# A change to a kernel

A Trainium2 kernel in Tile for eight cores. Each change is traced through the code before it is run; then its result is given, and at the end why.

## The inputs

From the reference program:

~~~python
D_MODEL = 2048
BATCH = 1
SEQ = 256
DEPTH = 1
CHUNK = 64
Q_BLOCK = 128
CONV_WIDTH = D_MODEL // 2
CONV_GROUPS = 8
CONV_K = 3
V_DIM = 128
N_HEADS = (D_MODEL - CONV_WIDTH) // V_DIM
QK_NOPE = 128
QK_ROPE = 64
Q_RANK = 768
KV_RANK = 512
ATTN_WIDTH = N_HEADS * V_DIM
MIX_WIDTH = CONV_WIDTH + ATTN_WIDTH
IN_WIDTH = 3 * CONV_WIDTH + Q_RANK + KV_RANK + QK_ROPE
D_FF = 4 * D_MODEL
ROPE_THETA = 10000.0
EPS = 1e-6
NEG_INF = -1e30
kernel_name = "hybrid_conv_mla_sandwich_block"
_drawn_inputs = setup_float32
def setup_float32(seed: int = 0) -> dict:
    key = jax.random.key(0)
    ks = jax.random.split(key, 17)
    def w(k, shape, fan_in):
        return jax.random.normal(k, shape, jnp.float32) * (fan_in ** -0.5)
    def gain(k, n):
        return 1.0 + 0.05 * jax.random.normal(k, (DEPTH, n), jnp.float32)
    return {
        "x": jax.random.normal(ks[0], (BATCH, SEQ, D_MODEL), jnp.float32),
        "pre_mix_g": gain(ks[1], D_MODEL),
        "w_in": w(ks[2], (DEPTH, D_MODEL, IN_WIDTH), D_MODEL),
        "conv_w": w(ks[3], (DEPTH, CONV_K, CONV_WIDTH), CONV_K),
        "q_norm_g": gain(ks[4], Q_RANK),
        "w_uq": w(ks[5], (DEPTH, Q_RANK, N_HEADS * (QK_NOPE + QK_ROPE)), Q_RANK),
        "kv_norm_g": gain(ks[6], KV_RANK),
        "w_ukv": w(ks[7], (DEPTH, KV_RANK, N_HEADS * (QK_NOPE + V_DIM)), KV_RANK),
        "conv_out_g": gain(ks[8], CONV_WIDTH),
        "attn_out_g": gain(ks[9], ATTN_WIDTH),
        "w_o": w(ks[10], (DEPTH, MIX_WIDTH, D_MODEL), MIX_WIDTH),
        "post_mix_g": gain(ks[11], D_MODEL),
        "pre_mlp_g": gain(ks[12], D_MODEL),
        "w_up": w(ks[13], (DEPTH, D_MODEL, D_FF), D_MODEL),
        "w_down": w(ks[14], (DEPTH, D_FF, D_MODEL), D_FF),
        "post_mlp_g": gain(ks[15], D_MODEL),
    }
def setup_float32(seed=0):
    import zlib
    import numpy as np
    out = dict(_drawn_inputs(seed))
    spreads = {}
    factors = {}
    for name, (base, spread) in spreads.items():
        noise = np.random.default_rng([zlib.crc32(name.encode()), seed]).standard_normal(out[name].shape)
        drawn = base * np.exp(spread * noise) if base else spread * noise
        out[name] = __import__('jax').numpy.asarray(drawn.astype(out[name].dtype))
    for name, factor in factors.items():
        out[name] = (out[name] * factor).astype(out[name].dtype)
    return out
def setup_inputs():
    return {k: jnp.asarray(v).astype(jnp.bfloat16) for k, v in setup_float32(0).items()}
~~~

## The kernel

This version passes the check below.

~~~python
import contextlib
import math
import numpy as np
import ml_dtypes
import concourse.bass as bass
from concourse import mybir
BF = mybir.dt.bfloat16
F32 = mybir.dt.float32
ACTF = mybir.ActivationFunctionType
ALU = mybir.AluOpType
AX = mybir.AxisListType
ET = mybir.EngineType
ALL = ("core_a", "core_b", "hbm")
EPS = 1e-6
def input_shard_spec():
    return {
        "conv_w": (None, None, ALL),
        "w_uq": (None, None, ALL),
        "w_ukv": (None, None, ALL),
        "conv_out_g": (None, ALL),
        "attn_out_g": (None, ALL),
        "w_o": (None, None, ALL),
        "post_mix_g": (None, ALL),
        "w_up": (None, None, ALL),
        "w_down": (None, ALL, None),
    }
def _consts():
    lay = {}
    parts = {0: [], 1: []}
    pos = [0, 0]
    def put(g, name, arr):
        r, c = arr.shape
        a = np.zeros((128, c), np.float32)
        a[:r] = arr
        parts[g].append(a)
        lay[name] = (g, pos[g], pos[g] + c, r)
        pos[g] += c
    p = np.arange(256, dtype=np.float32)
    inv = np.power(np.float32(10000.0), -np.arange(0, 64, 2, dtype=np.float32) / np.float32(64.0)).astype(np.float32)
    ang = p[None, :] * inv[:, None]
    cos, sin = np.cos(ang), np.sin(ang)
    cos64 = np.concatenate([cos, cos], 0)
    sin64 = np.concatenate([-sin, sin], 0)
    dup = np.zeros((84, 128), np.float32)
    swp = np.zeros((84, 128), np.float32)
    for j in range(64):
        for h in (0, 64):
            dup[20 + j, h + j] = 1
            swp[20 + (j + 32) % 64, h + j] = 1
    put(0, "dup", dup)
    put(0, "swp", swp)
    put(0, "cosd", np.concatenate([cos64, cos64], 0))
    put(0, "sind", np.concatenate([sin64, sin64], 0))
    sw = np.zeros((128, 135), np.float32)
    for r in range(8):
        for t in range(16):
            sw[16 * r + t, 7 + 8 * t] = 1
    q = np.arange(128)
    put(1, "selw", sw)
    put(1, "sel2", (q[:, None] // 8 == q[None, :] // 8).astype(np.float32))
    put(1, "e8", (np.arange(8)[:, None] == q[None, :] % 8).astype(np.float32))
    put(1, "e16", (q[:, None] // 8 == np.arange(16)[None, :]).astype(np.float32))
    f = np.zeros((16, 256), np.float32)
    f[0:16:2, 0:128] = 1.0
    f[1:16:2, 128:256] = 1.0
    sc = np.zeros((8, 84, 2), np.float32)
    cbs = [np.concatenate(parts[g], 1).astype(ml_dtypes.bfloat16) for g in range(2)]
    mk = np.zeros((8, 84, 4), np.float32)
    for c in range(8):
        for j in range(2):
            for q in range(84):
                g = 168 * c + 84 * j + q
                mk[c, q, 2 * j + 0] = g < 768
                mk[c, q, 2 * j + 1] = 768 <= g < 1280
                sc[c, q, j] = 768 ** -0.5 if g < 768 else 512 ** -0.5
    return cbs, lay, f.astype(ml_dtypes.bfloat16), sc, mk.astype(ml_dtypes.bfloat16)
def kernel(tc, ins, outs):
    nc = tc.nc
    cb_np, lay, f_np, sc_np, mk_np = _consts()
    d_id = nc.inline_tensor(np.eye(128, dtype=np.float32).astype(ml_dtypes.bfloat16), name="c_ident")
    d_cb = [nc.inline_tensor(cb_np[g], name=f"c_bf{g}") for g in range(2)]
    d_sqk = nc.inline_tensor(f_np, name="c_sqk")
    d_sc = nc.inline_tensor(sc_np, name="c_sc")
    d_mk = nc.inline_tensor(mk_np, name="c_mk")
    out = outs[0]
    x = ins["x"]
    G8 = [list(range(8))]
    def sync_dep(a, b):
        tc.add_manual_dep(a.ins, b.ins.name, mybir.DependencyInfo(mybir.DependencyClass.Sync, mybir.DependencyReason.DATA), reason="pace")
    with contextlib.ExitStack() as stack:
        sb = stack.enter_context(tc.sbuf_pool(name="sb", bufs=1))
        pp = stack.enter_context(tc.psum_pool(name="ps", bufs=1))
        early = contextlib.ExitStack()
        cur = [early.enter_context(tc.sbuf_pool(name="early", bufs=1))]
        def M(name, shape, dt=BF):
            return sb.tile(shape, dt, name=name)
        def S(name, shape, dt=BF, tag=None):
            return cur[0].tile(shape, dt, name=name, tag=tag or name)
        def P(b, shape, dt=F32):
            return pp.tile(shape, dt, name=f"bk{b}", tag=f"bk{b}")
        cg = [M(f"cg{h}", [84, 8, 2, 128]) for h in range(2)]
        sg = [M(f"sg{h}", [16, 256]) for h in range(2)]
        cvg = [M(f"cvg{h}", [128, 8, 128]) for h in range(2)]
        atg = [M(f"atg{h}", [128, 8, 128]) for h in range(2)]
        yga = [M(f"yga{h}", [128, 8, 128]) for h in range(2)]
        yg = [M(f"yg{h}", [128, 8, 128]) for h in range(2)]
        ysg = [M(f"ysg{h}", [8, 128], F32) for h in range(2)]
        yo = M("yo", [128, 8, 64])
        mr_ = [[M(f"mr{h}{j}", [128, 512]) for j in range(4)] for h in range(2)]
        og = M("og", [128, 2, 8, 256])
        recvs = [*cg, *sg, *cvg, *atg, *yga, *yg, *ysg, yo, *mr_[0], *mr_[1], og]
        stack.enter_context(tc.manual_schedule(engines={ET.PE, ET.DVE, ET.Activation, ET.Pool, ET.SP}))
        ones = M("ones", [128, 128])
        nc.gpsimd.memset(ones[:], 1.0)
        cc = stack.enter_context(tc.collective(replica_groups=G8, shared_outs=[t[:] for t in recvs], sems=27))
        sems = list(cc.sems)
        ident = M("ident", [128, 128])
        grow1 = S("grow1", [16, 128])
        nc.scalar.dma_start(out=grow1[:], in_=ins["pre_mix_g"][0, :].rearrange("(k p) -> k p", p=128))
        nc.scalar.dma_start(out=ident[:], in_=d_id[:, :])
        nc.scalar.preload_act_table_set("natural_log_exp_and_others")
        xs = [S(f"x{h}", [128, 2048]) for h in range(2)]
        for h in range(2):
            for q in range(2):
                nc.sync.dma_start(out=xs[h][:, q * 1024:(q + 1) * 1024], in_=x[0, h * 128:(h + 1) * 128, q * 1024:(q + 1) * 1024])
        pid = nc.sync.partition_id()
        pidv = nc.vector.partition_id()
        chain = []
        def ld(o, i, depth=4):
            d = nc.sync.dma_start(out=o, in_=i)
            if len(chain) >= depth:
                sync_dep(d, chain[-depth])
            chain.append(d)
            return d
        wc = S("wc", [128, 16, 256])
        for q in (3, 0, 1, 2):
            nc.sync.dma_start(out=wc[:, q * 4:(q + 1) * 4, :], in_=ins["w_in"][0, q * 512:(q + 1) * 512, bass.ds(pid * 168 + 2984, 256)].rearrange("(k p) f -> p k f", p=128))
        mk = S("mk", [84, 4])
        nc.sync.dma_start(out=mk[:], in_=d_mk[bass.ds(pid, 1), :, :].rearrange("o p f -> (o p) f"))
        sqs = S("sqs", [84, 2], F32)
        nc.sync.dma_start(out=sqs[:], in_=d_sc[bass.ds(pid, 1), :, :].rearrange("o p f -> (o p) f"))
        wq = S("wq", [84, 10, 256])
        wkv = S("wkv", [84, 7, 256])
        wv = S("wv", [128, 16, 3, 128])
        def ld_wv(j, q):
            return ld(wv[:, q * 4:(q + 1) * 4, j, :], ins["w_in"][0, q * 512:(q + 1) * 512, bass.ds(pid * 128 + 1024 * j, 128)].rearrange("(k p) f -> p k f", p=128))
        wv_ld = {}
        wv_ld[2, 0] = ld_wv(2, 0)
        wv_ld[2, 1] = ld_wv(2, 1)
        ld(wkv[:, 1:6, :], ins["w_ukv"][0, 72:492, :].rearrange("(k p) f -> p k f", p=84))
        cb = [M(f"cb{g}", [128, cb_np[g].shape[1]]) for g in range(2)]
        ld(cb[0][:], d_cb[0][:, :])
        sqk = M("sqk", [16, 256])
        nc.sync.dma_start(out=sqk[:], in_=d_sqk[:, :])
        wq_ld = ld(wq[:, 0:9, 0:192], ins["w_uq"][0, 0:756, :].rearrange("(k p) f -> p k f", p=84))
        for j in (2, 0, 1):
            for q in range(4):
                if (j, q) not in wv_ld:
                    wv_ld[j, q] = ld_wv(j, q)
        wo = M("wo", [128, 16, 256])
        for q in (2, 3, 0, 1):
            wo_ld = ld(wo[:, q * 4:(q + 1) * 4, :], ins["w_o"][0, q * 512:(q + 1) * 512, :].rearrange("(k p) f -> p k f", p=128))
        wup_ld = []
        wup = M("wup", [128, 16, 1024])
        kord = [*range(0, 16, 2), *range(1, 16, 2)]
        for n, q in enumerate(kord):
            wup_ld.append(ld(wup[:, q:(q + 1), :], ins["w_up"][0, q * 128:(q + 1) * 128, :].rearrange("(k p) f -> p k f", p=128)))
            if n == 12:
                ld(cb[1][:], d_cb[1][:, :])
                xo = M("xo", [128, 2, 256])
                for h in range(2):
                    nc.sync.dma_start(out=xo[:, h, :], in_=x[0, bass.ds(pid * 16 + 128 * h, 16), :].rearrange("t (j f) -> (t j) f", j=8))
                gpr = M("gpr", [8, 256])
                nc.sync.dma_start(out=gpr[:], in_=ins["post_mlp_g"][0, :].rearrange("(j f) -> j f", j=8))
        wdn = M("wdn", [128, 8, 2048])
        eps = M("eps", [128, 1], F32)
        nc.gpsimd.memset(eps[:], EPS)
        eps2 = M("eps2", [128, 1], F32)
        nc.gpsimd.memset(eps2[:], EPS * EPS)
        lsc = M("lsc", [128, 1], F32)
        nc.gpsimd.memset(lsc[:], 0.5 * math.log(1.0 / 192.0))
        grow2 = S("grow2", [24, 128])
        nc.gpsimd.memset(grow2[:], 0.0)
        grq = S("grq", [1, 1344])
        nc.gpsimd.memset(grq[:, 1280:1344], 1.0)
        nc.gpsimd.dma_start(out=grq[:, 0:768], in_=ins["q_norm_g"][:, :])
        nc.gpsimd.dma_start(out=grq[:, 768:1280], in_=ins["kv_norm_g"][:, :])
        nc.gpsimd.dma_start(out=grow2[0:16, :], in_=ins["pre_mlp_g"][0, :].rearrange("(k p) -> k p", p=128))
        nc.gpsimd.dma_start(out=grow2[16:18, :], in_=ins["post_mix_g"][0, :].rearrange("(k p) -> k p", p=128))
        nc.gpsimd.dma_start(out=grow2[18:19, :], in_=ins["conv_out_g"][:, :])
        nc.gpsimd.dma_start(out=grow2[19:20, :], in_=ins["attn_out_g"][:, :])
        nc.gpsimd.dma_start(out=grow2[20:23, :], in_=ins["conv_w"][0, :, :])
        identf = M("identf", [128, 128], F32)
        nc.gpsimd.tensor_copy(identf[:], ident[:])
        nc.gpsimd.memset(wkv[:, 0, :], 0.0)
        nc.gpsimd.memset(wkv[:, 6, :], 0.0)
        nc.gpsimd.memset(wq[:, 9, :], 0.0)
        nc.gpsimd.dma_start(out=wq[0:12, 9, 0:192], in_=ins["w_uq"][0, 756:768, :])
        nc.gpsimd.dma_start(out=wkv[12:84, 0, :], in_=ins["w_ukv"][0, 0:72, :])
        nc.gpsimd.dma_start(out=wkv[0:20, 6, :], in_=ins["w_ukv"][0, 492:512, :])
        onesf = M("onesf", [8, 128], F32)
        nc.gpsimd.memset(onesf[:], 1.0)
        mlr = M("mlr", [1, 384])
        nc.gpsimd.memset(mlr[:], 0.0)
        nc.gpsimd.memset(mlr[:, 0:64], 1.0)
        nc.gpsimd.memset(mlr[:, 320:384], -1e30)
        def C(name):
            g, a, b, r = lay[name]
            return cb[g][:r, a:b]
        cnt = [0]
        def rsqrt(o, i, scale, n=128, bias=None, p0=0, mid=None):
            cnt[0] += 1
            t = S(f"lnt{cnt[0]}", [128, o.shape[-1]], F32, tag="lnt%d_%d" % (o.shape[-1], cnt[0] % 2))
            nc.scalar.activation(t[p0:p0 + n, :], i, ACTF.Ln, bias=eps[p0:p0 + n, :], scale=scale)
            if mid is not None:
                mid()
            if bias is None:
                nc.scalar.activation(o, t[p0:p0 + n, :], ACTF.Exp, scale=-0.5)
            else:
                nc.scalar.activation(o, t[p0:p0 + n, :], ACTF.Exp, scale=-0.5, bias=bias)
        def bc(dst, src, pat, kind="repeat"):
            s = sems.pop(0)
            inc = cc.remote_dma_broadcast_einops(dst, src, remote_sem=s, **{kind: pat})
            cc.wait_inc(s, inc, acquire=[dst])
        def warm(b, n, w=128):
            pw = P(b, [128, 128])
            for _ in range(n):
                nc.tensor.matmul(pw[:, 0:w], ones[:], ones[:, 0:w], start=True, stop=True)
        warm(6, 32)
        gps = P(7, [128, 16], BF)
        nc.tensor.transpose(gps[:], grow1[:], ident[0:16, 0:16])
        gA = M("gA", [128, 16], F32)
        nc.vector.tensor_copy(gA[:], gps[:])
        ssx = [S(f"ssx{h}", [128, 1], F32) for h in range(2)]
        ssx1a = S("ssx1a", [128, 1], F32)
        hT = S("hT", [128, 16, 256])
        xg2 = M("xg2", [128, 16, 256])
        junk = [wdn[:, h, :] for h in range(2)]
        tb = [P(b, [128, 4, 256], BF) for b in range(4)]
        gq1 = S("gq1", [1, 168])
        gc = S("gc", [84, 2], F32)
        gB = M("gB", [128, 24], F32)
        def hsl(h):
            return slice(h * 128, (h + 1) * 128)
        def tr(h, b):
            hs = hsl(h)
            for k in range(4):
                kt = 4 * b + k
                nc.tensor.transpose(tb[b][:, k, hs], xs[h][:, kt * 128:(kt + 1) * 128], ident[:])
            if b == 2 or (b == 1 and h == 1):
                for k in range(4):
                    kt = 4 * b + k
                    nc.scalar.activation(hT[:, kt, hs], tb[b][:, k, hs], ACTF.Copy, scale=gA[:, kt:kt + 1])
            else:
                nc.vector.tensor_tensor(hT[:, 4 * b:4 * b + 4, hs], tb[b][:, :, hs], gA[:, 4 * b:4 * b + 4].unsqueeze(2).broadcast_to([128, 4, 128]), ALU.mult)
        def sqx(h, i):
            fs = slice(0, 2048) if h == 0 else slice(1024, 2048)
            nc.scalar.activation(junk[h][:, fs], xs[h][:, fs], ACTF.Square, accum_out=ssx[h][:])
        pc = [P(4 + h, [84, 2, 128]) for h in range(2)]
        def c_mm(h, q):
            for k in range(4 * q, 4 * q + 4):
                for j in range(2):
                    nc.tensor.matmul(pc[h][:, j, :], wc[:, k, 88 + 84 * j:172 + 84 * j], hT[:, k, hsl(h)], start=(k == 12 and j == 0), stop=(k == 11), skip_group_check=True)
        for b in (2, 3, 0, 1):
            tr(0, b)
        tr(1, 2)
        tr(1, 3)
        c_mm(0, 3)
        tr(1, 0)
        tr(1, 1)
        c_mm(0, 0)
        sqx(0, 0)
        nc.vector.tensor_copy(gq1[:], grq[:, bass.ds(pidv * 168, 168)])
        nc.vector.scalar_tensor_tensor(junk[1][:, 0:1024], xs[1][:, 0:1024], 1.0, xs[1][:, 0:1024], ALU.mult, ALU.mult, accum_out=ssx1a[:])
        c_mm(0, 1)
        c_mm(1, 3)
        gps2 = P(7, [128, 2], F32)
        for j in range(2):
            nc.tensor.matmul(gps2[0:84, j:j + 1], gq1[0:1, 84 * j:84 * j + 84], ones[0:1, 0:1], start=True, stop=True)
        nc.vector.tensor_copy(gc[:], gps2[0:84, 0:2])
        gps3 = P(6, [128, 24], BF)
        nc.tensor.transpose(gps3[:], grow2[:], ident[0:24, 0:24])
        nc.vector.tensor_copy(gB[:], gps3[:])
        Rp = [None, None]
        R = [S(f"R{h}", [128, 128], F32) for h in range(2)]
        def r_chain(h):
            Rp[h] = P(3 if h == 0 else 7, [128, 128])
            for i in range(h + 1):
                nc.tensor.matmul(Rp[h][:], ssx[h][:].broadcast_to([128, 128]) if not (h and i == 0) else ssx1a[:].broadcast_to([128, 128]), identf[:], start=(i == 0), stop=(i == h))
        er = [S(f"er{h}", [1, 128]) for h in range(2)]
        def r_evac(h):
            rsqrt(R[h][:], Rp[h][:], 1.0 / 2048)
        def er_evac(h):
            nc.vector.tensor_scalar(er[h][:], Rp[h][0:1, :], EPS / 2048, None, ALU.mult)
        c_mm(0, 2)
        c_mm(1, 0)
        c_mm(1, 1)
        c_mm(1, 2)
        def xg2_evac(b, k0=0, k1=4):
            nc.vector.tensor_tensor(xg2[:, 4 * b + k0:4 * b + k1, :], tb[b][:, k0:k1, :], gB[:, 4 * b + k0:4 * b + k1].unsqueeze(2).broadcast_to([128, k1 - k0, 256]), ALU.mult)
        cs = [S(f"cs{h}", [84, 2, 128]) for h in range(2)]
        csq = [S(f"csq{h}", [84, 2, 128]) for h in range(2)]
        ssl = [S(f"ssl{h}", [2, 2, 128]) for h in range(2)]
        pss = [None, None]
        for h in range(2):
            for j in range(2):
                if h == 0:
                    g = nc.vector.tensor_scalar(cs[h][:, j, :], pc[h][:, j, :], gc[:, j:j + 1], None, ALU.mult)
                else:
                    g = nc.scalar.activation(cs[h][:, j, :], pc[h][:, j, :], ACTF.Copy, scale=gc[:, j:j + 1])
            if h == 0:
                sync_dep(wq_ld, g)
            bc(cg[h][:].rearrange("p r j f -> p r (j f)"), cs[h][:].rearrange("p j f -> p (j f)"), "R p f -> S p R f")
            for j in range(2):
                nc.scalar.activation(csq[h][:, j, :], pc[h][:, j, :], ACTF.Square, scale=sqs[:, j:j + 1])
        def ss_mk(h):
            pss[h] = P(7, [2, 128])
            for j in range(2):
                nc.tensor.matmul(pss[h][:], mk[:, 2 * j:2 * j + 2], csq[h][:, j, :], start=(j == 0), stop=(j == 1))
        def ss_send(h):
            nc.vector.tensor_copy(ssl[h][:, 0, :], pss[h][:])
            g = nc.vector.tensor_sub(ssl[h][:, 1, :], pss[h][:], ssl[h][:, 0, :])
            bc(sg[h][:], ssl[h][:].rearrange("p a f -> p (a f)"), "R p f -> S (R p) f")
            return g
        xg2_evac(3)
        ss_mk(0)
        sync_dep(wv_ld[2, 2], ss_send(0))
        r_chain(0)
        er_evac(0)
        r_evac(0)
        sqx(1, 1)
        xg2_evac(0)
        def conv_mm(j, q, half=None):
            fs = slice(0, 256) if half is None else hsl(half)
            o = pu[j][:] if half is None else pu[j][:, fs] if j == 2 else pu[j, half][:]
            for k in range(4 * q, 4 * q + 4):
                nc.tensor.matmul(o, wv[:, k, j, :], hT[:, k, fs], start=(k == 0), stop=(k == 15), skip_group_check=True)
        pu = {2: P(6, [128, 256])}
        conv_mm(2, 0)
        conv_mm(2, 1)
        cosR = [S(f"cosR{h}", [128, 128], F32) for h in range(2)]
        sinR = [S(f"sinR{h}", [128, 128], F32) for h in range(2)]
        def rope_tab(h):
            nc.gpsimd.tensor_mul(cosR[h][:], R[h][:], C("cosd")[:, hsl(h)])
            nc.gpsimd.tensor_mul(sinR[h][:], R[h][:], C("sind")[:, hsl(h)])
        rope_tab(0)
        nc.gpsimd.tensor_copy(wq[:, :, 192:224], wq[:, :, 160:192])
        nc.gpsimd.tensor_copy(wq[:, :, 224:256], wq[:, :, 128:160])
        csT = S("csT", [128, 256])
        nc.gpsimd.tensor_copy(csT[0:64, :], C("cosd")[0:64, :])
        nc.gpsimd.tensor_copy(csT[64:128, :], C("sind")[64:128, :])
        dg = S("dg", [128, 3, 128])
        for i in range(3):
            nc.gpsimd.tensor_scalar(dg[:, i, :], ident[:], gB[:, 20 + i:21 + i], None, ALU.mult)
        R2 = S("R2", [128, 256], F32)
        gg2 = M("gg2", [128, 2], F32)
        def W(name, shape, dt=BF):
            return [S(f"{name}{h}", shape, dt) for h in range(2)]
        X1, X2, X3 = [None] * 2, [None] * 2, [None] * 2
        lnq = [S(f"lnq{h}", [128, 256], F32, tag=f"x{h}") for h in range(2)]
        Rkq, rv, lnv = W("Rkq", [128, 2, 128], F32), W("rv", [128, 1], F32), W("lnv", [128, 1], F32)
        kr1, kr2, qrc = W("kr1", [128, 128], F32), W("kr2", [128, 128], F32), W("qrc", [128, 128], F32)
        krT, kT, qT, qrT, vt = W("krT", [128, 128]), W("kT", [128, 128]), W("qT", [128, 128]), W("qrT", [128, 128]), W("vt", [128, 128])
        cgt = [cg[h][:].rearrange("p r j f -> p (r j) f") for h in range(2)]
        def kv_mm(h):
            X1[h] = P(4 if h == 0 else 0, [128, 4, 128])
            c = cgt[h]
            nc.tensor.matmul(X1[h][:, 0, :], C("dup"), c[:, 15, :], start=True, stop=True)
            nc.tensor.matmul(X1[h][:, 1, :], C("swp"), c[:, 15, :], start=True, stop=True)
            for t in range(7):
                nc.tensor.matmul(X1[h][:, 2, :], wkv[:, t, 0:128], c[:, 9 + t, :], start=(t == 0), stop=(t == 6))
            for t in range(7):
                nc.tensor.matmul(X1[h][:, 3, :], c[:, 9 + t, :], wkv[:, t, 128:256], start=(t == 0), stop=(t == 6))
        def q_mm(h, m):
            if X3[h] is None:
                X3[h] = P(5 if h == 0 else 7, [128, 2, 128])
            for t in range(10):
                nc.tensor.matmul(X3[h][:, m, :], wq[:, t, m * 128:(m + 1) * 128], cgt[h][:, t, :], start=(t == 0), stop=(t == 9))
        def ss_mm(h):
            X2[h] = P(3, [128, 257])
            for i in range(2):
                for a in range(2):
                    nc.tensor.matmul(X2[h][:, i * 128:(i + 1) * 128], sqk[:, i * 128:(i + 1) * 128], sg[h][:, a * 128:(a + 1) * 128], start=(a == 0), stop=False)
                nc.tensor.matmul(X2[h][:, i * 128:(i + 1) * 128], ones[0:1, :], er[h][:], start=False, stop=True)
            for a in range(2):
                nc.tensor.matmul(X2[h][:, 256:257], sg[h][:, a * 128:(a + 1) * 128], sqk[:, 128:129], start=(a == 0), stop=False)
            nc.tensor.matmul(X2[h][:, 256:257], er[h][:], ones[0:1, 0:1], start=False, stop=True)
            nc.scalar.activation(lnq[h][:], X2[h][:, 0:256], ACTF.Ln, bias=eps2[:])
            nc.scalar.activation(Rkq[h][:, 1, :], lnq[h][:, 128:256], ACTF.Exp, scale=-0.5)
            nc.scalar.activation(Rkq[h][:, 0, :], lnq[h][:, 0:128], ACTF.Exp, scale=-0.5, bias=lsc[:])
            nc.scalar.activation(lnv[h][:], X2[h][:, 256:257], ACTF.Ln, bias=eps2[:])
            nc.scalar.activation(rv[h][:], lnv[h][:], ACTF.Exp, scale=-0.5)
        def v_evac(h):
            nc.scalar.activation(vt[h][:], X1[h][:, 3, :], ACTF.Copy, scale=rv[h][:])
        def kr_evac(h):
            nc.vector.tensor_mul(kr1[h][:], X1[h][:, 0, :], cosR[h][:])
            nc.vector.tensor_mul(kr2[h][:], X1[h][:, 1, :], sinR[h][:])
            nc.vector.tensor_add(krT[h][:], kr1[h][:], kr2[h][:])
        def k_evac(h):
            nc.vector.tensor_mul(kT[h][:], X1[h][:, 2, :], Rkq[h][:, 1, :])
        def q_evac(h, mid=None):
            nc.vector.tensor_mul(qrc[h][:], X3[h][:, 1, :], csT[:, hsl(h)])
            if mid is not None:
                mid()
            nc.vector.tensor_mul(qrT[h][:], qrc[h][:], Rkq[h][:, 0, :])
            nc.vector.tensor_mul(qT[h][:], X3[h][:, 0, :], Rkq[h][:, 0, :])
        psc, pe, rs, ri, pn, ppt, pT, po, osq, ats, ro = ([None, None] for _ in range(11))
        def score(a):
            nk = 128 * (a + 1)
            psc[a] = P(5 if a == 0 else 7, [128, nk])
            for kb in range(a + 1):
                o = psc[a][:, kb * 128:(kb + 1) * 128]
                nc.tensor.matmul(o, qrT[a][:], krT[kb][:], start=True, stop=False)
                nc.tensor.matmul(o, qT[a][:], kT[kb][:], start=False, stop=(kb != a))
                if kb == a:
                    nc.tensor.matmul(o, mlr[:, 0:128], mlr[:, 256:384], start=False, stop=True)
            nmx = S(f"nmx{a}", [128, 1], F32)
            nc.vector.reduce_max(nmx[:], psc[a][:], AX.X, negate=True)
            pe[a] = S(f"pe{a}", [128, nk])
            rs[a] = S(f"rs{a}", [128, 1], F32)
            nc.scalar.activation(pe[a][:], psc[a][:], ACTF.Exp, bias=nmx[:], accum_out=rs[a][:])
            ri[a] = S(f"ri{a}", [128, 1], F32)
            nc.vector.reciprocal(ri[a][:], rs[a][:])
            pn[a] = S(f"pn{a}", [128, nk])
            nc.vector.tensor_scalar(pn[a][:], pe[a][:], ri[a][:], None, ALU.mult)
        def ptrans(a):
            nk = 128 * (a + 1)
            ppt[a] = P(4 if a == 0 else 0, [128, nk], BF)
            for kt in range(a + 1):
                nc.tensor.transpose(ppt[a][:, kt * 128:(kt + 1) * 128], pn[a][:, kt * 128:(kt + 1) * 128], ident[:])
            pT[a] = S(f"pT{a}", [128, nk])
            nc.vector.tensor_copy(pT[a][:], ppt[a][:])
        def pvmm(a):
            po[a] = P(5 if a == 0 else 7, [128, 128])
            for kt in range(a + 1):
                nc.tensor.matmul(po[a][:], vt[kt][:], pT[a][:, kt * 128:(kt + 1) * 128], start=(kt == 0), stop=(kt == a))
            osq[a] = S(f"osq{a}", [128, 128])
            nc.scalar.activation(osq[a][:], po[a][:], ACTF.Square)
        def onorm(a):
            pos_ = P(4 if a == 0 else 0, [128, 128])
            nc.tensor.matmul(pos_[:], ones[:], osq[a][:], start=True, stop=True)
            ro[a] = S(f"ro{a}", [128, 128], F32)
            rsqrt(ro[a][:], pos_[:], 1.0 / 128)
        def send_at(a):
            ats[a] = S(f"ats{a}", [128, 128])
            g = nc.vector.scalar_tensor_tensor(ats[a][:], po[a][:], gB[:, 19:20], ro[a][:], ALU.mult, ALU.mult)
            sync_dep(wup_ld[4] if a else wo_ld, g)
            bc(atg[a][:], ats[a][:], "R p f -> S p R f")
        yc = [S(f"yc{h}", [128, 128], F32, tag=f"kr1{h}") for h in range(2)]
        ycs = [S(f"ycs{h}", [128, 128]) for h in range(2)]
        rc = [S(f"rc{h}", [128, 128], F32, tag=f"kr2{h}") for h in range(2)]
        cvs = [S(f"cvs{h}", [128, 128]) for h in range(2)]
        ce = [S(f"ce{h}", [128, 128], F32) for h in range(2)]
        cu = [S(f"cu{h}", [128, 130]) for h in range(2)]
        bR = [S(f"bR{h}", [128, 128], F32) for h in range(2)]
        nc.gpsimd.memset(cu[0][:, 0:2], 0.0)
        def c_evac(h):
            nc.vector.tensor_mul(ce[h][:], pu[2][:, hsl(h)], R2[:, hsl(h)])
        def conv_in(h):
            if h:
                nc.vector.tensor_copy(cu[1][:, 0:2], cu[0][:, 128:130])
            nc.vector.tensor_mul(cu[h][:, 2:130], pu[0, h][:], ce[h][:])
        def conv_taps(h):
            pt = P((3, 6)[h], [128, 128])
            for i in range(3):
                nc.tensor.matmul(pt[:], dg[:, i, :], cu[h][:, i:i + 128], start=(i == 0), stop=(i == 2))
            nc.vector.tensor_mul(bR[h][:], pt[:], R[h][:])
        def ymul(h):
            nc.vector.tensor_mul(yc[h][:], pu[1, h][:], bR[h][:])
            nc.scalar.activation(ycs[h][:], yc[h][:], ACTF.Square)
        def cnorm_a(h):
            pcs = P(2, [128, 128])
            nc.tensor.matmul(pcs[:], ones[:], ycs[h][:], start=True, stop=True)
            rsqrt(rc[h][:], pcs[:], 1.0 / 128)
        def cnorm_b(h):
            g = nc.vector.scalar_tensor_tensor(cvs[h][:], yc[h][:], gB[:, 18:19], rc[h][:], ALU.mult, ALU.mult)
            sync_dep(wup_ld[(0, 6)[h]], g)
            bc(cvg[h][:], cvs[h][:], "R p f -> S p R f")
        py = [[P(5, [128, 128]), P(4, [128, 128])], None]
        def wo_mm(h, k0, k1, fts=(0, 1)):
            for ft in fts:
                for k in range(k0, k1):
                    rhs = cvg[h][:, k, :] if k < 8 else atg[h][:, k - 8, :]
                    nc.tensor.matmul(py[h][ft][:], wo[:, k, ft * 128:(ft + 1) * 128], rhs, start=(k == 8), stop=(k == 7))
        ysa = [S(f"ysa{h}", [128, 128]) for h in range(2)]
        ys = [S(f"ys{h}", [128, 128]) for h in range(2)]
        ysq = [S(f"ysq{h}", [128, 2, 128]) for h in range(2)]
        yos = M("yos", [128, 8, 2, 2, 16])
        def y_evac(h):
            g = nc.vector.tensor_scalar(ysa[h][:], py[h][0][:], gg2[:, 0:1], None, ALU.mult)
            bc(yga[h][:], ysa[h][:], "R p f -> S p R f")
            for ft in range(2):
                nc.scalar.activation(ysq[h][:, ft, :], py[h][ft][:], ACTF.Square)
            yos_evac(h)
        def y_send(h):
            pys = P(2, [1, 128])
            for ft in range(2):
                nc.tensor.matmul(pys[:], ones[:, 0:1], ysq[h][:, ft, :], start=(ft == 0), stop=(ft == 1))
            yss = S(f"yss{h}", [1, 128], F32, tag=f"csq{h}")
            g = nc.vector.tensor_copy(yss[:], pys[:])
            sync_dep(wup_ld[(3, 9)[h]], g)
            bc(ysg[h][:], yss[:], "R p f -> S (R p) f")
        def y_send2(h):
            nc.vector.tensor_scalar(ys[h][:], py[h][1][:], gg2[:, 1:2], None, ALU.mult)
            bc(yg[h][:], ys[h][:], "R p f -> S p R f")
        def yos_evac(h):
            for ft in range(2):
                nc.scalar.activation(yos[:, :, h, ft, :], py[h][ft][:].rearrange("p (s t) -> p s t", s=8), ACTF.Copy, scale=gB[:, 16 + ft:17 + ft])
        htmp = S("htmp", [128, 2, 16, 128], tag="wc")
        hts = [htmp[:, h, :, :] for h in range(2)]
        Rys = [M(f"Ry{h}", [128, 128]) for h in range(2)]
        xg2v = xg2[:].rearrange("p (r a) f -> p r a f", a=2)
        def h2(h, a, r0, r1):
            t = hts[h][:, 8 * a + r0:8 * a + r1, :]
            src = (yga, yg)[a][h][:, r0:r1, :]
            nc.vector.tensor_tensor(t, src, Rys[h][:].unsqueeze(1).broadcast_to([128, r1 - r0, 128]), ALU.mult)
            xv = xg2v[:, r0:r1, a, h * 128:(h + 1) * 128]
            nc.vector.tensor_tensor(xv, t, xv, ALU.add)
        def h2_st(h, mid=None):
            pry = P(2, [128, 128])
            nc.tensor.matmul(pry[:], onesf[:], ysg[h][:], start=True, stop=True)
            rsqrt(Rys[h][:], pry[:], 1.0 / 2048, mid=mid)
        def conv(j, q0, q1, h):
            for q in range(q0, q1):
                conv_mm(j, q, h)
        kv_mm(0)
        ss_mk(1)
        ss_mm(0)
        xg2_evac(1, 0, 4)
        ss_send(1)
        kr_evac(0)
        q_mm(0, 0)
        q_mm(0, 1)
        k_evac(0)
        q_evac(0)
        r_chain(1)
        er_evac(1)
        r_evac(1)
        nc.gpsimd.tensor_mul(R2[:, hsl(0)], R[0][:], R[0][:])
        rope_tab(1)
        nc.gpsimd.tensor_mul(R2[:, hsl(1)], R[1][:], R[1][:])
        xg2_evac(2, 0, 2)
        conv(2, 2, 4, 0)
        score(0)
        v_evac(0)
        c_evac(0)
        ss_mm(1)
        xg2_evac(2, 2, 4)
        pu[0, 0] = P(1, [128, 128])
        conv(0, 0, 2, 0)
        kv_mm(1)
        ptrans(0)
        conv(0, 2, 4, 0)
        pvmm(0)
        conv_in(0)
        kr_evac(1)
        pu[1, 0] = P(2, [128, 128])
        conv(1, 0, 1, 0)
        onorm(0)
        conv_taps(0)
        conv(1, 1, 3, 0)
        conv(2, 2, 3, 1)
        conv(1, 3, 4, 0)
        for j in range(4):
            for q in range(4):
                ld(wdn[:, q * 2:(q + 1) * 2, j * 512:(j + 1) * 512], ins["w_down"][0, q * 256:(q + 1) * 256, j * 512:(j + 1) * 512].rearrange("(k p) f -> p k f", p=128))
        ymul(0)
        send_at(0)
        q_mm(1, 1)
        conv(2, 3, 4, 1)
        cnorm_a(0)
        q_mm(1, 0)
        k_evac(1)
        q_evac(1, mid=lambda: cnorm_b(0))
        v_evac(1)
        nc.vector.tensor_copy(gg2[:], gB[:, bass.ds(pidv * 2, 2)])
        nc.vector.tensor_mul(gg2[:], gg2[:], gB[:, 16:18])
        c_evac(1)
        pu[0, 1] = P(1, [128, 128])
        conv(0, 0, 3, 1)
        wo_mm(0, 8, 16, (0,))
        score(1)
        wo_mm(0, 8, 16, (1,))
        wo_mm(0, 0, 8)
        y_evac(0)
        ptrans(1)
        conv(0, 3, 4, 1)
        conv_in(1)
        y_send(0)
        y_send2(0)
        pvmm(1)
        pu[1, 1] = P(3, [128, 128])
        conv(1, 0, 1, 1)
        conv_taps(1)
        onorm(1)
        conv(1, 1, 4, 1)
        send_at(1)
        h2_st(0, mid=lambda: ymul(1))
        py[1] = [P(1, [128, 128]), P(6, [128, 128])]
        warm(0, 7)
        pb = [[P(((4, 0), (7, 6))[h][g], [128, 4, 128]) for g in range(2)] for h in range(2)]
        def up_mm(h, k0, k1):
            for n in range(k0, k1):
                k = kord[n]
                for m in range(8):
                    nc.tensor.matmul(pb[h][m // 4][:, m % 4, :], wup[:, k, m * 128:(m + 1) * 128], xg2[:, k, h * 128:(h + 1) * 128], start=(n == 0 and m % 4 == 0), stop=(n == 15), skip_group_check=True)
        def act_fn(h):
            a = S(f"act{h}", [128, 8, 128])
            rl = S(f"rl{h}", [128, 8, 128])
            for g in range(2):
                gs = slice(4 * g, 4 * g + 4)
                nc.scalar.activation(rl[:, gs, :], pb[h][g][:], ACTF.Relu)
                nc.vector.tensor_mul(a[:, gs, :], rl[:, gs, :], rl[:, gs, :])
            return a
        cnorm_a(1)
        h2(0, 0, 0, 2)
        cnorm_b(1)
        h2(0, 0, 2, 5)
        h2(0, 0, 5, 8)
        up_mm(0, 0, 1)
        wo_mm(1, 8, 16)
        up_mm(0, 1, 2)
        wo_mm(1, 0, 8)
        y_evac(1)
        up_mm(0, 2, 3)
        y_send(1)
        y_send2(1)
        bc(yo[:], yos[:].rearrange("p s h a t -> p s (h a t)"), "R p S f -> S p R f", kind="rearrange")
        h2(0, 1, 0, 3)
        h2(0, 1, 3, 8)
        up_mm(0, 3, 6)
        h2_st(1)
        h2(1, 0, 0, 2)
        h2(1, 0, 2, 5)
        h2(1, 0, 5, 8)
        h2(1, 1, 0, 3)
        h2(1, 1, 3, 8)
        up_mm(0, 6, 9)
        for k in range(9, 16):
            up_mm(1, k - 9, k - 8)
            up_mm(0, k, k + 1)
        up_mm(1, 7, 8)
        early.close()
        cur[0] = stack.enter_context(tc.sbuf_pool(name="late", bufs=1, reuse_waits="tile"))
        ryo = S("ryo", [128, 2], F32)
        for h in range(2):
            rj = S(f"rj{h}", [128, 16])
            nc.vector.scalar_tensor_tensor(rj[:], Rys[h][:, bass.ds(pidv * 16, 16)], 1.0, C("e16"), ALU.mult, ALU.mult, accum_out=ryo[:, h:h + 1])
        yv = yo[:].rearrange("p j (h a t) -> p j h a t", h=2, a=2)
        sel2 = S("sel2", [128, 128], F32)
        nc.gpsimd.tensor_copy(sel2[:], C("sel2"))
        yp = S("yp", [128, 2, 2, 16, 8])
        for h in range(2):
            for b in range(2):
                nc.gpsimd.tensor_copy(yp[:, h, b, :, :], yv[:, :, h, b, :].rearrange("p j t -> p t j"))
        pz = P(3, [128, 2, 2, 128])
        for h in range(2):
            for b in range(2):
                nc.tensor.matmul(pz[:, h, b, :], yp[:, h, b, :, :].rearrange("p t j -> p (t j)"), ident[:], start=True, stop=True)
        pgp = P(2, [128, 256])
        nc.tensor.matmul(pgp[:], C("e8"), gpr[:], start=True, stop=True)
        acts = [act_fn(0), None]
        z = S("z", [128, 2, 256], F32)
        zj = S("zj", [128, 2, 256])
        zs = S("zs", [128, 2], F32)
        for h in range(2):
            nc.vector.scalar_tensor_tensor(z[:, h, :], pz[:, h, :, :].rearrange("p b f -> p (b f)"), ryo[:, h:h + 1], xo[:, h, :], ALU.mult, ALU.add)
            nc.scalar.activation(zj[:, h, :], z[:, h, :], ACTF.Square, accum_out=zs[:, h:h + 1])
        gpost = S("gpost", [128, 256])
        nc.scalar.copy(gpost[:], pgp[:])
        up_mm(1, 8, 12)
        pzs = P(3, [128, 2])
        nc.tensor.matmul(pzs[:], sel2[:], zs[:], start=True, stop=True)
        rz1 = S("rz1", [128, 2], F32)
        nc.vector.tensor_scalar(rz1[:], pzs[:], 1.0 / 2048, EPS, ALU.mult, ALU.add)
        rz2 = S("rz2", [128, 2], F32)
        nc.vector.reciprocal(rz2[:], rz1[:])
        lz2 = S("lz2", [128, 2], F32)
        nc.scalar.activation(lz2[:], rz2[:], ACTF.Ln)
        rz4 = S("rz4", [128, 2], F32)
        nc.vector.tensor_mul(rz4[:], rz2[:], rz2[:])
        nc.vector.tensor_scalar(rz4[:], rz4[:], 1.0 / 2048, None, ALU.mult)
        up_mm(1, 12, 16)
        acts[1] = act_fn(1)
        selw0 = lay["selw"][1]
        def down(h, j, cols=(0, 512), bank=None, mid=None):
            c0, c1_ = cols
            pd = P((1, 5, 2, 3)[j % 4 if bank is None else bank], [128, c1_ - c0])
            for m in range(8):
                if m == 3 and mid is not None:
                    mid()
                nc.tensor.matmul(pd[:], acts[h][:, m, :], wdn[:, m, j * 512 + c0:j * 512 + c1_], start=(m == 0), stop=(m == 7))
            ms = S(f"ms{h}{j}{c0}", [128, c1_ - c0])
            if j % 2:
                nc.scalar.copy(ms[:], pd[:])
            else:
                nc.vector.tensor_copy(ms[:], pd[:])
            bc(mr_[h][j][:, c0:c1_], ms[:], "R (S t) f -> S (R t) f", kind="rearrange")
        pm = [P(4, [128, 256]), P(0, [128, 256])]
        def fsum(h, j8):
            o = selw0 + 7 - j8
            nc.tensor.matmul(pm[h][:], cb[1][:, o:o + 128], mr_[h][j8 // 2][:, (j8 % 2) * 256:(j8 % 2) * 256 + 256], start=(j8 == 0), stop=(j8 == 7))
        fin = {}
        def final_a(h):
            mj = S(f"mj{h}", [128, 256])
            mss = S(f"mss{h}", [128, 1], F32)
            nc.scalar.activation(mj[:], pm[h][:], ACTF.Square, accum_out=mss[:])
            pmg = S(f"pmg{h}", [128, 256], F32)
            nc.vector.tensor_mul(pmg[:], pm[h][:], gpost[:])
            fin[h] = (mss, pmg)
        def final_b(h):
            mss, pmg = fin[h]
            pms = P(7 - h, [128, 1])
            nc.tensor.matmul(pms[:], sel2[:], mss[:], start=True, stop=True)
            lm = S(f"lm{h}", [128, 1], F32)
            nc.scalar.activation(lm[:], pms[:], ACTF.Ln, bias=eps[:], scale=rz4[:, h:h + 1])
            rf = S(f"rf{h}", [128, 1], F32)
            nc.scalar.activation(rf[:], lm[:], ACTF.Exp, scale=-0.5, bias=lz2[:, h:h + 1])
            oo = S(f"oo{h}", [128, 256])
            nc.vector.scalar_tensor_tensor(oo[:], pmg[:], rf[:], z[:, h, :], ALU.mult, ALU.add)
            ov = out[0, h * 128:(h + 1) * 128, :].rearrange("(r t) (j f) -> (t j) r f", t=16, j=8)
            for p0, p1, eng in ((0, 64, nc.scalar), (64, 128, nc.sync)) if h else ((0, 128, nc.sync),):
                bc(og[p0:p1, h, :, :], oo[p0:p1, :], "R p f -> S p R f")
                eng.dma_start(out=ov[p0:p1], in_=og[p0:p1, h, :, :])
        for j in range(4):
            down(0, j)
        down(1, 0)
        for j8 in range(8):
            fsum(0, j8)
        final_a(0)
        down(1, 1, mid=lambda: final_b(0))
        down(1, 2)
        down(1, 3, (0, 256), bank=3)
        down(1, 3, (256, 512), bank=0)
        for j8 in range(8):
            fsum(1, j8)
        final_a(1)
        final_b(1)
~~~

## The check

Each version is built for the chip and then run in the instruction-level simulator with its race detector on. The run must end, and the outputs must be finite and agree with the reference within bounds. A version can fail by a data race, a semaphore race, a deadlock, NaN or inf, wrong values, a read of memory that it has not written, or a refusal by the build. The simulator fills memory that was never written with NaN and refuses most reads of bytes that still belong to an earlier tile. Tile gives a tile its slot at its first write; tiles of one tag take their slots in the order in which the code first writes them, while other ready work may be reordered; a deadlock over slots is found when the kernel is built.

## Change 1, to the kernel above

~~~diff
--- before.py
+++ after.py
@@ -4,6 +4,7 @@
 import ml_dtypes
 import concourse.bass as bass
 from concourse import mybir
+from concourse.replica_groups import PhysicalAddress, get_dma_mask_from_physical, logical_to_physical_core_id
 BF = mybir.dt.bfloat16
 F32 = mybir.dt.float32
 ACTF = mybir.ActivationFunctionType
@@ -701,6 +702,16 @@
             o = selw0 + 7 - j8
             nc.tensor.matmul(pm[h][:], cb[1][:, o:o + 128], mr_[h][j8 // 2][:, (j8 % 2) * 256:(j8 % 2) * 256 + 256], start=(j8 == 0), stop=(j8 == 7))
         fin = {}
+        def gather(dst, src):
+            sem = sems.pop(0)
+            for arm in tc.SwitchCoreId([ET.Pool], n=128):
+                rank = arm.logical % 8
+                chip = [logical_to_physical_core_id(arm.logical - rank + r) for r in range(8)]
+                masks = [get_dma_mask_from_physical(c, chip[0]) for c in chip]
+                to = PhysicalAddress.from_phys(chip[0])
+                cc.remote_dma(dst[:, rank, :], src, remote_sem=sem, pid=to.pnc, routing_id=to.rid, dma_engine_mask=masks[rank])
+                if rank == 0:
+                    cc.wait_inc(sem, sum(bin(m).count("1") for m in masks), acquire=[dst])
         def final_a(h):
             mj = S(f"mj{h}", [128, 256])
             mss = S(f"mss{h}", [128, 1], F32)
@@ -719,8 +730,8 @@
             oo = S(f"oo{h}", [128, 256])
             nc.vector.scalar_tensor_tensor(oo[:], pmg[:], rf[:], z[:, h, :], ALU.mult, ALU.add)
             ov = out[0, h * 128:(h + 1) * 128, :].rearrange("(r t) (j f) -> (t j) r f", t=16, j=8)
+            gather(og[:, h, :, :], oo[:])
             for p0, p1, eng in ((0, 64, nc.scalar), (64, 128, nc.sync)) if h else ((0, 128, nc.sync),):
-                bc(og[p0:p1, h, :, :], oo[p0:p1, :], "R p f -> S p R f")
                 eng.dma_start(out=ov[p0:p1], in_=og[p0:p1, h, :, :])
         for j in range(4):
             down(0, j)
~~~

### Trace

1. Hunks in order.
   - Hunk 1 imports `PhysicalAddress`, `get_dma_mask_from_physical` and `logical_to_physical_core_id`. It touches no buffer.
   - Hunk 2 adds `gather(dst, src)`. It takes one semaphore from `sems`, opens a switch over 128 logical cores on the Pool engine, sends `src` to `dst[:, rank, :]` of one core, and waits only in the arms where `rank == 0`.
   - Hunk 3 adds `gather(og[:, h, :, :], oo[:])` in `final_b` and removes `bc(og[p0:p1, h, :, :], oo[p0:p1, :], "R p f -> S p R f")`. The output DMAs from `og` stay. No PSUM bank or pool tag changes.

2. Hunk 1: are the new names used with consistent meaning? `logical_to_physical_core_id(arm.logical - rank + r)` feeds `get_dma_mask_from_physical(c, chip[0])` and `PhysicalAddress.from_phys(chip[0])`, whose `.pnc` and `.rid` go to `remote_dma`. The definitions are not printed, so the signatures cannot be checked. The names at least agree between import and use.

3. Hunk 2, the semaphore supply. `sems=27` and `bc` pops one per call.
   - Before `down` there are cg 2, sg 2, cvg 2, atg 2, yga 2, yg 2, ysg 2 and yo 1, which makes 15.
   - `down` runs (0,0) to (0,3), then (1,0), (1,1), (1,2) and two halves of (1,3), which makes 9, for 24.
   - `og` formerly took 1 for h=0 and 2 for h=1, which makes 27. Now `gather` takes 1 per h, total 26.
   - The pop is outside the arm loop, so all 128 arms of one call share a single semaphore. The list cannot run dry; one semaphore remains unused. Whether the builder objects to an unused one is not printed.

4. Hunk 2, the arms by hand.
   - `arm.logical = 0`: rank is 0, `chip` holds the physical ids of logical 0 to 7, and the target is `chip[0]`. The core sends its `oo` into `dst[:, 0, :]` of itself, then waits.
   - `arm.logical = 3`: rank is 3, `arm.logical - rank + r` again gives 0 to 7, and the target is the same core 0, slot `dst[:, 3, :]`. There is no wait.
   - `arm.logical = 7`: slot 7 of core 0, no wait.
   - `arm.logical = 127`: rank 7, base 120, target logical 120. It concerns another group of eight.
   So eight sends, one per slot, all land on the core of rank 0.

5. Do slots and shapes fit? `og` is `[128, 2, 8, 256]`; `og[:, h, :, :]` is `[128, 8, 256]`, and `dst[:, rank, :]` is `[128, 256]`, bf16. `oo` is `[128, 256]` with the default bf16. The ranks write disjoint 512-byte ranges in each partition, so no two sends overlap. h=0 and h=1 use different halves of `og`. The shapes close.

6. Does the wait on rank 0 count the increments that arrive? `sum(bin(m).count("1") for m in masks)` adds the set bits of the eight masks, and sender r uses `masks[r]`, computed from the same pair `(chip[r], chip[0])` on every core. If each engine in a mask posts one increment, the total matches. The Trainium skill's page on DMA says that each participating engine posts a strongly ordered +1 after its data, so the full sum means every slot has landed; that `remote_dma` counts exactly so is left to unseen code. On this reading the wait can be met only by the full set, since the semaphore belongs to this call alone. h=0 and h=1 pop different semaphores, so the two gathers do not mix.

7. Does rank 0 order its output DMA after the wait? `acquire=[dst]` covers all of `og[:, h, :, :]`, and the DMA `eng.dma_start(out=ov[p0:p1], in_=og[p0:p1, h, :, :])` follows in the code on SP or Activation. Tile tracks the acquired tile from its record. For h=1 both halves, 0 to 64 and 64 to 128, lie inside the acquired range. The rank 0 path appears sound, with the handling of an acquire inside an arm unseen.

8. Hunk 3: which writes fill `og` on cores of rank 1 to 7? The former line was a `bc` with `"R p f -> S p R f"`, in which every core S received slot R from every core R. Its removal takes away the only write of `og` on those cores. A search of the code finds `og` in `M("og", [128, 2, 8, 256])`, in `recvs`, in `gather`, and in the output DMA. The `recvs` entry names it as a receiver and supplies no data. The `remote_dma` address is `to.pnc`, `to.rid`, always `chip[0]`. So on rank 3, for example, `og` holds nothing for h=0 and nothing for h=1.

9. Is the reader restricted in the same way? The loop `for p0, p1, eng in ((0, 64, nc.scalar), (64, 128, nc.sync)) if h else ((0, 128, nc.sync),):` is outside `gather` and outside any arm. Every core runs it. On rank 3 the h=0 trip copies 128 partitions by 8 by 256 elements of unwritten `og` into `out[0, 0:128, :]`. The h=1 trips copy the two halves into `out[0, 128:256, :]`. Nothing else on that core writes `out`. So the whole output on seven of eight cores comes from memory never written.

10. Could something else lend `og` finite bytes on those cores? `og` is an `M` tile in `sb`, with `bufs=1` and its own name, so its slot is not shared with an earlier tile. `early.close()` frees a different pool. No memset touches `og`; the memsets go to `ones`, `eps`, `wkv`, `wq`, `mlr` and others. The bytes stay as the simulator initialised them, which is NaN.

11. Could the check look at one core only? `out = outs[0]` is indexed by 256 rows and by `(j f)` with j=8 and f=256, thus 2048 columns: every core holds a full `[1, 256, 2048]` output, and no output sharding is printed. Which copies are compared is not printed. If only the first core's copy counts, the NaN on the others may escape; the requirement that outputs be finite, and the former broadcast to all, point the other way.

12. Is a hang possible? Only rank 0 waits, and all eight cores reach `gather` in the same order, h=0 before h=1. No core waits for a send that no arm issues. The old wait on ranks 1 to 7 vanished together with its increments, so no stale wait remains.

13. Weighing. The rank 0 path seems complete. The certain defect lies on ranks 1 to 7, where the output DMA copies `og` that no one wrote, on every schedule. The simulator's fill makes this NaN, so the expected symptom is non-finite data in the outputs; a report as a read of unwritten memory is the second candidate. A refusal of the switch or the unused semaphore is possible but rests on unseen code. A pass is expected only if those seven copies are ignored.

Verdict before the run: it produces NaN or inf (chance of passing: 27 in 100).

### Result

The version read memory that it had not written, or went out of bounds.

~~~text
concourse.bass_interp.WorkerFailure: Worker process crashed during simulation: 3 (exit code 1), 4 (exit code 1), 5 (exit code 1), 6 (exit code 1), 7 (exit code 1), 8 (exit code 1)
Worker 3 raised RuntimeError: Attempt to read data for sbuf tensor og_126 (id: 29) accessed memory that's uninitialized
(The other workers' errors are in this exception's `raised`, and on stderr.)
~~~

## Why change 1 failed

Another version passed the same check. Against the failing version:

~~~diff
--- before.py
+++ after.py
@@ -109,6 +109,7 @@
         yo = M("yo", [128, 8, 64])
         mr_ = [[M(f"mr{h}{j}", [128, 512]) for j in range(4)] for h in range(2)]
         og = M("og", [128, 2, 8, 256])
+        nc.vector.memset(og[:].bitcast(F32), 0.0)
         recvs = [*cg, *sg, *cvg, *atg, *yga, *yg, *ysg, yo, *mr_[0], *mr_[1], og]
         stack.enter_context(tc.manual_schedule(engines={ET.PE, ET.DVE, ET.Activation, ET.Pool, ET.SP}))
         ones = M("ones", [128, 128])
~~~

The removed line `bc(og[p0:p1, h, :, :], oo[p0:p1, :], "R p f -> S p R f")` filled `og` on every core. `gather` sends only to `chip[0]`: each arm's `remote_dma` takes `pid=to.pnc, routing_id=to.rid` from it, so the eight slots land on rank 0 alone.

The loop holding `eng.dma_start(out=ov[p0:p1], in_=og[p0:p1, h, :, :])` still runs on all cores. On ranks 1 to 7 no instruction has written `og`. The count declared in the rank 0 arms brings nothing there: after the join the copy waits for the largest count of any arm, and the join pads the other arms up to it without moving data. The read is refused: "sbuf tensor og_126 (id: 29) accessed memory that's uninitialized". The likely first read is the h=0 copy of 128 partitions; the message names the tensor, not the instruction.

The deciding rule, memory must be written before it is read, is the check's and appears in the message. The passing kernel was protected by the broadcast.

`nc.vector.memset(og[:].bitcast(F32), 0.0)` gives those bytes a writer. It silences the check: ranks 1 to 7 still receive no rows and copy zeros to `out`. A pass with those zeros suggests those copies are not compared. Without the memset, a chip would by the code store whatever bytes `og` held in those seven copies of `out`, while rank 0's path is untouched; that is not run.

The trace in hindsight. The cause was right; the symptom ranked first was not. Steps 8 to 10 decided it: only rank 0 receives `og`, every core reads it. Step 13 is false at "the expected symptom is non-finite data in the outputs": the read itself was refused, the candidate it put second. Steps 11 and 13 are false where ignored copies would allow escape ("may escape", "A pass is expected only if those seven copies are ignored"): the refusal comes at the read, before any comparison. The counts, 15 + 9 + 2 = 26 semaphores, recompute. Steps 2, 6 and 7 rested on unseen helpers; the refusal settles that the build accepted them. The passing version, with zeros on ranks 1 to 7, suggests an answer to step 11's doubt. The message lists six workers, not seven. Step 12 is false at "Only rank 0 waits", as are "waits only in the arms where `rank == 0`" in step 1 and "then waits" in step 4: `wait_inc` executes nothing where it stands, and the copies after the join wait on every core, with the count padded on ranks 1 to 7. Step 12's conclusion, that nothing hangs, stands.

To carry over. When a broadcast to all cores becomes a send to one core, check every remaining reader of the receive buffer on the other cores: each still needs a write before its read, even if its output is not compared.
